# A change to a kernel

A Trainium2 kernel in raw Bass. Each change is traced through the code before it is run; then its result is given, and at the end why.

## The inputs

From the reference program:

~~~python
D_MODEL = 1024
BATCH = 1
SEQ = 256
DEPTH = 2
DEC_BATCH = 1
DEC_SEQ = 64
PAST_LEN = 512
CHUNK = 64
Q_BLOCK = 128
RET_HEADS = 4
RET_DK = D_MODEL // 16
RET_DV = 2 * RET_DK
DIFF_HEADS = 4
DIFF_DH = D_MODEL // 16
DIFF_DV = 2 * DIFF_DH
D_FF = ((8 * D_MODEL // 3 + 255) // 256) * 256
ROPE_THETA = 10000.0
EPS = 1e-6
N_SUB = 3
RET_QK_W = RET_HEADS * RET_DK
RET_V_W = RET_HEADS * RET_DV
DIFF_QK_W = DIFF_HEADS * 2 * DIFF_DH
DIFF_V_W = DIFF_HEADS * DIFF_DV
IN_SIZES = (RET_QK_W, RET_QK_W, RET_V_W, RET_V_W, DIFF_QK_W, DIFF_QK_W, DIFF_V_W)
D_IN = sum(IN_SIZES)
MIX_W = RET_V_W + DIFF_V_W
kernel_name = "hybrid_retention_diffattn_streaming_step"
_drawn_inputs = setup_inputs
def setup_inputs(seed: int = 0) -> dict:
    key = jax.random.key(seed)
    ks = jax.random.split(key, 20)
    f32 = jnp.float32
    nrm = lambda k, shp, s: jax.random.normal(k, shp, f32) * s
    return {
        "x_prompt": nrm(ks[0], (BATCH, SEQ, D_MODEL), 1.0),
        "x_sample": nrm(ks[1], (DEC_BATCH, DEC_SEQ, D_MODEL), 1.0),
        "cache_k": nrm(ks[2], (DEPTH, DEC_BATCH, PAST_LEN, DIFF_HEADS, 2, DIFF_DH), 1.0),
        "cache_v": nrm(ks[3], (DEPTH, DEC_BATCH, PAST_LEN, DIFF_HEADS, DIFF_DV), 1.0),
        "state_ret": nrm(ks[4], (DEPTH, DEC_BATCH, RET_HEADS, RET_DK, RET_DV), 0.5),
        "c_prompt": nrm(ks[5], (BATCH, D_MODEL), 1.0),
        "c_sample": nrm(ks[6], (DEC_BATCH, D_MODEL), 1.0),
        "w_ada": nrm(ks[7], (DEPTH, D_MODEL, N_SUB * 3 * D_MODEL), 0.5 * D_MODEL ** -0.5),
        "b_ada": nrm(ks[8], (DEPTH, N_SUB * 3 * D_MODEL), 0.01),
        "g_norm": 1.0 + nrm(ks[9], (DEPTH, N_SUB, D_MODEL), 0.01),
        "w_ff_up": nrm(ks[10], (DEPTH, 2, D_MODEL, 2 * D_FF), D_MODEL ** -0.5),
        "w_ff_down": nrm(ks[11], (DEPTH, 2, D_FF, D_MODEL), D_FF ** -0.5),
        "w_in": nrm(ks[12], (DEPTH, D_MODEL, D_IN), D_MODEL ** -0.5),
        "w_out": nrm(ks[13], (DEPTH, MIX_W, D_MODEL), MIX_W ** -0.5),
        "g_qk": 1.0 + nrm(ks[14], (DEPTH, 2, DIFF_DH), 0.01),
        "w_lambda": nrm(ks[15], (DEPTH, 4, DIFF_DH), 0.1),
        "g_sub": 1.0 + nrm(ks[16], (DEPTH, DIFF_DV), 0.01),
    }
def setup_inputs(seed=0):
    import zlib
    import numpy as np
    out = dict(_drawn_inputs(seed))
    spreads = {}
    factors = {'g_norm': 4.153, 'g_qk': 5.415, 'w_lambda': 8.0, 'g_sub': 23.549, 'cache_k': 8.0}
    for name, (base, spread) in spreads.items():
        noise = np.random.default_rng([zlib.crc32(name.encode()), seed]).standard_normal(out[name].shape)
        drawn = base * np.exp(spread * noise) if base else spread * noise
        out[name] = __import__('jax').numpy.asarray(drawn.astype(out[name].dtype))
    for name, factor in factors.items():
        out[name] = (out[name] * factor).astype(out[name].dtype)
    return out
~~~

## The kernel

This version passes the check below. Parts that the changes do not touch are left out, as marked.

~~~python
# ... lines 1 to 4 stand in the diff
F32 = mybir.dt.float32
F32R = mybir.dt.float32r
ALU = mybir.AluOpType
ACT = mybir.ActivationFunctionType
AX = mybir.AxisListType
P = 128
EPS = 1e-6
CHUNK = 64
PAST = 512
DEPTH = 2
D = 1024
SEQ = 256
DEC = 64
TOK = SEQ + DEC
KB = D // P
D_FF = 2816
FB = D_FF // P
HEADS = 4
DH = 64
DV = 128
ROWS = [P, P, DEC]
TILE0 = [0, P, SEQ]
GROUPS = [(0, SEQ), (SEQ, TOK)]
UP, DOWN, IN, OUT = FB, KB, 12, 4
S_UP1, S_DOWN1, S_IN, S_OUT = 0, UP, UP + DOWN, UP + DOWN + IN
S_UP2 = S_OUT + OUT
S_DOWN2 = S_UP2 + UP
STEPS = S_DOWN2 + DOWN
# ... lines 33 to 40 stand in the diff
T_MASK, T_RET, T_QDEC, T_KDEC = 1280, 1344, 2368, 2624
T_LAYER = 2636
T_ALL = 2640
NEG = -1e30
def shape_tables():
# ... lines 46 to 64 left out
    for h in range(HEADS):
        t[:, T_RET + 256 * h:T_RET + 256 * h + 256] = np.where(i >= j, np.exp(g[h] * np.maximum(i - j, 0)), 0.0)
        t[:, T_QDEC + 64 * h:T_QDEC + 64 * h + 64] = np.exp(g[h] * (np.arange(64) + 1.0))[None, :]
        for tile in range(3):
            last = SEQ - 1 - tile * P if tile < 2 else DEC - 1
            t[:, T_KDEC + 4 * tile + h] = np.exp(g[h] * (last - np.arange(P))) if tile < 2 else \
                np.where(np.arange(P) < DEC, np.exp(g[h] * (last - np.minimum(np.arange(P), DEC - 1))), 0)
    return t
def layer_tables():
    t = np.zeros((DEPTH, 4), np.float32)
    for l in range(DEPTH):
# ... lines 76 to 78 left out
def encoder(nc, x_prompt, x_sample, cache_k, cache_v, state_ret, c_prompt, c_sample, w_ada, b_ada, g_norm,
# ... lines 80 to 83 left out
    ada_d = w_ada.rearrange("l (k p) n -> l p k n", p=P)
    in_d = w_in.rearrange("l (k p) n -> l p k n", p=P)
# ... lines 86 to 96 left out
    with ExitStack() as ctx:
        def sb(name, shape, dt=F32):
            return ctx.enter_context(nc.sbuf_tensor(name, shape, dt))
        def sem(name):
            return ctx.enter_context(nc.semaphore(name))
# ... lines 102 to 104 left out
        x = sb("x", [P, KB, TOK])
        h_at = (nc.sbuf_base + 31) // 32 * 32
        h_hi = sb("h_hi", [P, KB, TOK], F32R)
        h_lo = sb("h_lo", [P, KB, TOK], F32R)
        tab = sb("tab", [P, T_ALL])
        ident = tab[:, T_ID:T_ID + P]
        ones = sb("ones", [P, P])
# ... lines 112 to 126 left out
        rstd, std = sb("rstd", [P, TOK]), sb("std", [P, TOK])
        eps_col = sb("eps_col", [P, 1])
        minus_half = sb("minus_half", [P, 8])
        t_buf = sb("t_buf", [P, 2, TOK])
        f_buf = sb("f_buf", [P, 2, TOK])
        small = sb("small", [P, 64])
        at = (nc.sbuf_base + 31) // 32 * 32
# ... lines 134 to 141 stand in the diff
        def region(a, b):
            o = used[0]
            used[0] += a * b
# ... lines 145 to 149 left out
        q_t, k_t = region(HEADS, TOK), region(HEADS, TOK)
        rqk_t = region(2 * HEADS, TOK)
# ... lines 152 to 158 left out
        used[0], arena_size = 0, 2 * KB * TOK
        arena = nc.alloc_sbuf_tensor_at("late", [P, arena_size], F32, offset=h_at)
# ... lines 161 to 163 left out
        ps = ctx.enter_context(nc.psum_tensor("ps", [P, 8, 512], F32))
        raw_landed = [sem(f"raw_landed{s}") for s in range(2)]
        hi_ready = sem("hi_ready")
# ... lines 167 to 173 stand in the diff
        const_landed = sem("const_landed")
        passed = sem("passed")
        ones_ready = sem("ones_ready")
# ... lines 177 to 183 left out
        sq_ready = sem("sq_ready")
        sq_used = sem("sq_used")
# ... lines 186 to 195 left out
        cache_landed, values_landed = sem("cache_landed"), sem("values_landed")
# ... lines 197 to 215 left out
        mix_turned, mix_hi, mix_lo = sem("mix_turned"), sem("mix_hi"), sem("mix_lo")
        y_turned, y_copied = sem("y_turned"), sem("y_copied")
        block = ctx.enter_context(nc.Block())
# ... lines 219 to 224 stand in the diff
        def mod_col(g, sub, kind, kb):
            m = (sub * 3 + kind) * KB
            return mod[:, g, bass.ds(m + kb, 1)] if not isinstance(kb, int) else mod[:, g, m + kb:m + kb + 1]
        def block_of(a, i):
            return a[:, i, :] if isinstance(i, int) else a[:, bass.ds(i, 1), :].rearrange("p a b -> p (a b)")
# ... lines 230 to 237 left out
        @block.sync
        def _(sp):
            for dst, src in ((tab[:], tables), (c_rows[0:8, :], c_prompt.rearrange("b (k p) -> (b k) p", p=P)),
                             (c_rows[8:16, :], c_sample.rearrange("b (k p) -> (b k) p", p=P))):
                sp.dma_start(dst, src).then_inc(const_landed, 16)
            for t in range(3):
                src = x_prompt[0, t * P:(t + 1) * P, :] if t < 2 else x_sample[0]
                sp.dma_start(x_nat[0:ROWS[t], t, :], src).then_inc(x_landed, 16)
            def load(l, s, j, parts):
                nn = l * (STEPS // 2) + s // 2 + j
                wait_apart(sp, lo_ready, 4 * nn + 2 * (s % 2) + 2)
                for dst, src in parts:
                    sp.dma_start(raw[s % 2][:, dst[0]:dst[1]].rearrange("p (k c) -> p k c", k=dst[2]), src)\
                        .then_inc(raw_landed[s % 2], 16)
            def load_up(l, f, s, i, j):
                load(l, s, j, [((hf * W_STD, (hf + 1) * W_STD, KB),
                                up_d[l, f, :, :, bass.ds(hf * D_FF + i * P, P)]) for hf in range(2)])
            def load_down(l, f, s, m, j):
# ... lines 256 to 281 stand in the diff
                        (param_rows[0:72, :], b_ada[l].rearrange("(r p) -> r p", p=P)),
                        (param_rows[72:96, :], g_norm[l].rearrange("s (k p) -> (s k) p", p=P)),
                        (lam_rows[:], w_lambda[l].rearrange("a b -> (a b)").partition_broadcast(P)),
                        (gqk_rows[:], g_qk[l].rearrange("a b -> (a b)").partition_broadcast(P)),
# ... lines 286 to 302 stand in the diff
                        sp.dma_start(cache_val, cv_d[l]).then_inc(values_landed, 16)
                        sp.dma_start(state_in[0:DH], st_d[l]).then_inc(values_landed, 16)
# ... lines 305 to 311 stand in the diff
            pe.wait_ge(const_landed, 48)
            pe.transpose(ps[:, 7, 0:16], c_rows[:], ident[0:16, 0:16]).then_inc(c_turned, 1)
# ... lines 314 to 319 left out
            def sum_squares(count, kb, last=None):
                pe.wait_ge(sq_ready, count)
                pe.matmul(ps[:, 6, 0:TOK], ones[:], t_buf[:, kb % 2, :], start=(kb == 0), stop=(kb == KB - 1),
                          skip_group_check=True).then_inc(sq_used, 1)
# ... lines 324 to 330 left out
            def half_ready(l, s, j, hf):
                nn = l * (STEPS // 2) + s // 2 + j
                pe.wait_ge(lo_ready, 4 * nn + 2 * (s % 2) + 5 + hf)
# ... lines 334 to 341 stand in the diff
                mm.then_inc(acc_turned, 1)
            def up_step(l, s, j, first):
                u = s % 2
                banks(l, s, j)
                for hf in range(2):
                    half_ready(l, s, j, hf)
                    for k in range(KB):
                        if first and hf == 0:
                            pe.wait_ge(hl_ready, l * 3 * KB + (0 if s == S_UP1 else 2 * KB) + k + 1)
                        o = hf * W_STD + k * P
                        mm = three(ps[:, 2 * u + hf, 0:TOK], w_hi[u][:, o:o + P], w_lo[u][:, o:o + P],
                                   h_hi[:, k, :], h_lo[:, k, :], k == 0, k == KB - 1)
                mm.then_inc(step_done, 1)
            def down_step(l, s, j, f, first):
                u = s % 2
                banks(l, s, j)
                for hf in range(2):
                    half_ready(l, s, j, hf)
                    for kk in range(FB // 2):
                        k = hf * (FB // 2) + kk
                        if first:
                            pe.wait_ge(g_ready, (l * 2 + f) * FB + k + 3)
                        mm = three(ps[:, 2 * u, 0:TOK], w_hi[u][:, k * P:(k + 1) * P], w_lo[u][:, k * P:(k + 1) * P],
                                   g_hi[:, k, :], g_lo[:, k, :], k == 0, k == FB - 1)
# ... lines 366 to 397 stand in the diff
                    wait_apart(pe, turn_copied, l * 16 + n - 1)
                for b in range(blocks):
# ... lines 400 to 402 left out
            def in_step(l, i):
                s, cb, kh = S_IN + i, i // 2, i % 2
                banks(l, s, 0)
                for hf in range(2):
                    half_ready(l, s, 0, hf)
                    for kk in range(2):
                        k = 4 * kh + 2 * hf + kk
                        if cb == 0:
                            pe.wait_ge(hl_ready, l * 3 * KB + KB + k + 1)
                        o = hf * W_STD + kk * 512
                        for t in range(3):
                            out = ps[0:ROWS[t], 3 * (cb % 2) + t, :]
# ... lines 415 to 420 left out
                mm.then_inc(step_done, 1)
            def scores(l, qt, h, n):
# ... lines 423 to 426 left out
                for c in range(2):
# ... lines 428 to 432 left out
                    else:
                        pe.matmul(ps[0:rows, b + c, :], q, cache_t[cs, h, :], start=True, stop=True)
                        mm = pe.matmul(ps[0:rows, 2 + c, DEC * (n % 2):DEC * (n % 2) + DEC], q,
                                       k_t[cs, h, SEQ:TOK], start=True, stop=True)
# ... lines 437 to 456 left out
            def retention(l):
# ... lines 458 to 463 left out
                for h in range(HEADS):
                    mm = pe.matmul(ps[0:DEC, 4, h * DEC:(h + 1) * DEC], rqk_t[0:DH, HEADS + h, SEQ:TOK],
                                   rqk_t[0:DH, h, SEQ:TOK], start=True, stop=True)
# ... lines 467 to 495 left out
            def out_step(l, i):
# ... lines 497 to 501 left out
                for hf in range(2):
                    half_ready(l, s, 0, hf)
                    for kk in range(4):
                        k = 4 * hf + kk
                        for m in range(2):
                            o = k * 256 + m * P
# ... lines 508 to 518 stand in the diff
                    if i == 3:
                        for t in range(3):
                            wait_apart(pe, nat_ready, l * 9 + t + 1)
# ... lines 522 to 536 left out
                pe.wait_ge(banks_free, l * STEPS + S_OUT + 2)
                wait_apart(pe, values_landed, 32 * l + 32)
                units = [(qt, h) for qt in (1, 0, 2) for h in range(HEADS)]
                scores(l, *units[0], 0)
                for n, (qt, h) in enumerate(units):
                    if n + 1 < len(units):
                        scores(l, *units[n + 1], n + 1)
# ... lines 544 to 553 left out
                ffn(l, 1, S_UP2)
            pe.wait_ge(x_ready, DEPTH * 3 * KB)
# ... lines 556 to 561 left out
        @block.scalar
        def _(act):
# ... lines 564 to 566 left out
            for t in range(3):
                act.wait_ge(x_turned, t + 1)
                for half in range(2):
                    last = act.activation(x[:, 4 * half:4 * half + 4, TILE0[t]:TILE0[t] + ROWS[t]],
                                          ps[:, 2 * t + half, :].rearrange("p (b r) -> p b r", b=4)[:, :, 0:ROWS[t]],
                                          ACT.Copy)
                last.then_inc(x_copied, 1)
            act.wait_ge(x_copied, 3)
            def square(count, kb, u):
                act.activation(t_buf[:, u, :], block_of(x, kb), ACT.Square).then_inc(sq_ready, 1)
            for kb in range(KB):
                if kb >= 2:
                    act.wait_ge(sq_used, kb - 1)
                square(kb, kb, kb % 2)
            def split(l, s, j=0):
                nn = l * (STEPS // 2) + s // 2 + j
                w = half_cols(s)
                act.wait_ge(raw_landed[s % 2], 32 * nn + 32)
                act.wait_ge(step_done, 2 * nn + s % 2 + 1)
                for hf in range(2):
                    act.activation(w_hi[s % 2][:, hf * w:(hf + 1) * w], raw[s % 2][:, hf * w:(hf + 1) * w],
                                   ACT.Copy).then_inc(hi_ready, 1)
            def norm_heads(l, i):
                act.wait_ge(sq_used, ((l * 3 + i) + 1) * KB)
                act.activation(std[:], ps[:, 6, 0:TOK], ACT.Sqrt, bias=eps_col[:]).then_inc(std_ready, 1)
# ... lines 592 to 594 left out
            def silu_up(l, s, j, f, i):
                nn = l * (STEPS // 2) + s // 2 + j
                act.wait_ge(step_done, 2 * nn + s % 2 + 3)
                act.wait_ge(gf_ready, l * 2 * FB + f * FB + i + 2 * j + 1)
                act.activation(t_buf[:, s % 2, :], ps[:, 2 * (s % 2), 0:TOK], ACT.Silu).then_inc(silu_ready, 1)
            def square_down(l, f, m, j=0):
                n = (l * 3 + 2 * f) * KB + m + 2 * j
                act.wait_ge(x_ready, n + 1)
                act.wait_ge(sq_used, KB + n - 1)
                act.activation(t_buf[:, m % 2, :], block_of(x, m + 2 * j), ACT.Square).then_inc(sq_ready, 1)
            def ffn(l, f, s0):
                with act.Fori(0, UP // 2 - 1) as j:
                    for u in range(2):
                        silu_up(l, s0 + u, j, f, u)
                        split(l, s0 + u + 2, j)
                for i in (UP - 2, UP - 1):
                    silu_up(l, s0 + i, 0, f, i)
                    split(l, s0 + i + 2)
                with act.Fori(0, 3) as j:
                    for u in range(2):
                        split_down = s0 + UP + u + 2
                        split(l, split_down, j)
                        square_down(l, f, u, j)
                for m in (6, 7):
                    if f == 0:
                        split(l, s0 + UP + m + 2)
# ... lines 621 to 626 left out
            with act.Fori(0, DEPTH) as l:
                act.wait_ge(lam_sums, l + 1)
                act.activation(lam_s[:, 2:4], lam_s[:, 0:2], ACT.Exp).then_inc(lam_exp, 1)
                split(l, 0)
                split(l, 1)
                norm_heads(l, 0)
                ffn(l, 0, S_UP1)
                norm_heads(l, 1)
                for i in range(IN):
                    n, cb, b = l * STEPS + S_IN + i, i // 2, 3 * ((i // 2) % 2)
# ... lines 637 to 650 left out
                    split(l, S_IN + i + 2)
                    if i % 2 == 0:
                        continue
                    kind = IN_ORDER[cb]
                    act.wait_ge(step_done, n + 3)
                    for t in range(3):
                        src = ps[0:ROWS[t], b + t, :]
                        if kind in (DQ, DK):
                            c = cb * 3 + t
# ... lines 660 to 666 left out
                def exps(n):
# ... lines 668 to 671 left out
                    for c in range(2):
                        bias = small[0:rows, sm + 4 + c:sm + 5 + c]
                        keys = (qt + 1) * P if qt < 2 else PAST
                        last = act.activation(pr[:, c, 0:keys], ps[0:rows, b + c, 0:keys], ACT.Exp, bias=bias,
                                              scale=DH ** -0.5, accum_out=small[0:rows, sm + 8 + c:sm + 9 + c])
                        if qt == 2:
                            last = act.activation(pr[:, c, PAST:PAST + DEC],
# ... lines 679 to 681 left out
                    last.then_inc(exp_ready, 1)
                for n in range(12):
# ... lines 684 to 691 left out
                    last = act.activation(probs_t[:, n % 2, 0:full * rows], ps[:, 6, 0:full * rows], ACT.Copy)
                    if qt == 2:
                        last = act.activation(probs_t[0:DEC, n % 2, full * rows:(full + 1) * rows],
                                              ps[0:DEC, 6, full * rows:(full + 1) * rows], ACT.Copy)
                    last.then_inc(p_copied, 1)
# ... lines 697 to 713 left out
                for i in range(OUT):
                    split(l, S_OUT + i + 2)
                    for m in (2 * i, 2 * i + 1):
                        n = (l * 3 + 1) * KB + m
                        act.wait_ge(x_ready, n + 1)
                        act.wait_ge(sq_used, KB + n - 1)
                        act.activation(t_buf[:, m % 2, :], x[:, m, :], ACT.Square).then_inc(sq_ready, 1)
                norm_heads(l, 2)
                ffn(l, 1, S_UP2)
            for t in range(3):
                act.wait_ge(y_turned, t + 1)
                act.activation(x_nat[0:ROWS[t], t, :], ps[0:ROWS[t], 2 * t:2 * t + 2, :].rearrange("p a b -> p (a b)"),
                               ACT.Copy).then_inc(y_copied, 1)
        @block.vector
# ... lines 728 to 734 stand in the diff
            dve.memset(ones[:], 1.0).then_inc(ones_ready, 1)
            dve.wait_ge(c_silu, 1)
            dve.wait_ge(const_landed, 48)
            def split(l, s, j=0):
                nn = l * (STEPS // 2) + s // 2 + j
                w = half_cols(s)
                for hf in range(2):
                    dve.wait_ge(hi_ready, 4 * nn + 2 * (s % 2) + hf + 1)
# ... lines 743 to 759 stand in the diff
                last.then_inc(ada_used, 1)
# ... lines 761 to 768 stand in the diff
            def finish_mod(m0, m1):
                dve.drain()
                for g in range(2):
                    dve.tensor_tensor(mod[:, g, m0:m1], mod[:, g, m0:m1], bias_t[:, m0:m1], ALU.add)
                dve.drain()
                for sub in range(3):
                    a = (sub * 3 + 1) * KB
                    if m0 <= a < m1:
                        for g in range(2):
                            dve.scalar_tensor_tensor(mod[:, g, a:a + KB], mod[:, g, a:a + KB], 1.0,
                                                     gain_t[:, sub * KB:(sub + 1) * KB], ALU.add, ALU.mult)
                    a += KB
                    if m0 <= a < m1 and sub != 1:
                        dve.tensor_scalar(mod[:, :, a:a + KB], mod[:, :, a:a + KB], 0.5, None, ALU.mult)
                dve.drain()
            def norm(l, i, sub):
# ... lines 785 to 787 left out
                for kb in range(KB):
                    dve.tensor_tensor(t_buf[:, kb % 2, :], x[:, kb, :], rstd[:], ALU.mult)
# ... lines 790 to 792 left out
                    for g, (a, b) in enumerate(GROUPS):
                        last = dve.tensor_scalar(f_buf[:, kb % 2, a:b], t_buf[:, kb % 2, a:b], mod_col(g, sub, 1, kb),
                                                 mod_col(g, sub, 0, kb), ALU.mult, ALU.add)
                    last.then_inc(hf_ready, 1)
            def gate_up(l, s, j, f, i):
                n = l * 2 * FB + f * FB + i + 2 * j
                dve.wait_ge(silu_ready, n + 1)
                dve.wait_ge(g_ready, n + 1)
                dve.tensor_tensor(f_buf[:, s % 2, :], ps[:, 2 * (s % 2) + 1, 0:TOK], t_buf[:, s % 2, :], ALU.mult)\
                    .then_inc(gf_ready, 1)
                dve.drain().then_inc(banks_free, 1)
            def update(l, s, j, bank, sub, m, mj):
                kb = m + mj if not isinstance(mj, int) else m + mj
                for g, (a, b) in enumerate(GROUPS):
                    xa = x[:, kb, a:b] if isinstance(kb, int) else \
                        x[:, bass.ds(kb, 1), a:b].rearrange("p a b -> p (a b)")
                    last = dve.scalar_tensor_tensor(xa, ps[:, bank, a:b], mod_col(g, sub, 2, kb), xa,
                                                    ALU.mult, ALU.add)
                last.then_inc(x_ready, 1)
            def down_evac(l, f, m, j=0):
                s = (S_DOWN1, S_DOWN2)[f] + m
                nn = l * (STEPS // 2) + s // 2 + j
                dve.wait_ge(step_done, 2 * nn + s % 2 + 3)
# ... lines 816 to 853 stand in the diff
                dve.drain()
                dve.tensor_scalar(dst, dst, width * EPS, None, ALU.add).then_inc(var_ready, 1)
                dve.wait_ge(pow_ready, count)
                if factor:
                    dve.tensor_scalar(dst, dst, factor, None, ALU.mult)
                    dve.drain()
            def rotate(dst, src, sin, cosed, interleaved, n):
# ... lines 861 to 863 left out
                else:
                    a, b = (lambda v: v[:, :, 0:32]), (lambda v: v[:, :, 32:64])
# ... lines 866 to 871 stand in the diff
                dve.tensor_tensor(lam_prod[:], lr[:, :, 0, :], lr[:, :, 1, :], ALU.mult)
                dve.drain()
                dve.tensor_reduce(lam_s[:, 0:2], lam_prod[:], AX.X, ALU.add).then_inc(lam_sums, 1)
                dve.tensor_scalar(gsub_c[:], gsub_rows[:], layer_c[:, 1:2], None, ALU.mult)
                for part in range(2):
                    for t in range(3):
                        g = gqk_rows[:, part, :]
                        dve.scalar_tensor_tensor(rope_c[:, part, t, :], tab[:, T_DC + 64 * t:T_DC + 64 * t + 64],
                                                 DH ** 0.5, g, ALU.mult, ALU.mult)
                        for o in range(2):
                            dve.scalar_tensor_tensor(rope_s[:, part, t, 32 * o:32 * o + 32],
                                                     tab[:, T_DS + 64 * t + 32 * o:T_DS + 64 * t + 32 * o + 32],
                                                     DH ** 0.5, g[:, 32 - 32 * o:64 - 32 * o], ALU.mult, ALU.mult)
                dve.wait_ge(param_turned, l + 1)
                dve.tensor_copy(bias_t[:], ps[:, 7, 0:72])
                dve.tensor_scalar(gain_t[:], ps[:, 7, 72:96], D ** 0.5, None, ALU.mult)
                dve.wait_ge(lam_exp, l + 1)
                dve.tensor_tensor(lam_s[:, 4:5], lam_s[:, 3:4], lam_s[:, 2:3], ALU.subtract)
                dve.drain()
# ... lines 891 to 901 stand in the diff
                ffn(l, 0, S_UP1)
                norm(l, 1, 1)
                for i in range(IN):
                    n, cb, b = l * STEPS + S_IN + i, i // 2, 3 * ((i // 2) % 2)
                    split(l, S_IN + i + 2)
# ... lines 907 to 909 left out
                    kind = IN_ORDER[cb]
                    dve.wait_ge(step_done, n + 3)
                    if kind in (DQ, DK):
                        dst, part = (q_nat, 0) if kind == DQ else (k_nat, 1)
                        for t in range(3):
                            rows, c = ROWS[t], cb * 3 + t
# ... lines 916 to 918 left out
                            dve.tensor_tensor(na, ps[0:rows, b + t, :].rearrange("p (n w) -> p n w", n=8),
                                              small[0:rows, 32:40].unsqueeze(2).to_broadcast([rows, 8, DH]), ALU.mult)\
# ... lines 921 to 929 left out
                    elif kind == RQK:
                        for t in range(3):
# ... lines 932 to 935 left out
                            for q in range(2):
# ... lines 937 to 939 left out
                                dve.tensor_tensor(na[:, q], src[:, q], c4, ALU.mult)
# ... lines 941 to 947 left out
                def maxima(n):
# ... lines 949 to 952 left out
                    if qt < 2:
                        m = tab[0:rows, T_MASK:T_MASK + 64].unsqueeze(1).to_broadcast([rows, 2, 64])
                        last = ps[0:rows, b:b + 2, keys - CHUNK:keys]
                        dve.tensor_tensor(last, last, m, ALU.add)
# ... lines 957 to 965 left out
                    dve.tensor_scalar(small[0:rows, sm + 4:sm + 6], small[0:rows, sm:sm + 2], -DH ** -0.5, None,
                                      ALU.mult).then_inc(max_ready, 1)
                for n in range(12):
# ... lines 969 to 982 left out
                    dve.tensor_scalar(rec[:, 1:2], rec[:, 1:2], lam_s[0:rows, 5:6], None, ALU.mult)
                    pr = prob_tile(n, rows)
                    dve.tensor_scalar(pr[:, 0, 0:keys], pr[:, 0, 0:keys], rec[:, 0:1], None, ALU.mult)
                    dve.drain()
                    dve.scalar_tensor_tensor(pr[:, 0, 0:keys], pr[:, 1, 0:keys], rec[:, 1:2], pr[:, 0, 0:keys],
                                             ALU.mult, ALU.add).then_inc(p_ready, 1)
                    if h == HEADS - 1:
                        dve.wait_ge(diff_sq, l * 3 + n // 4 + 1)
                        tile_rstd(l * 12 + 7 + n // 4, small[0:rows, 40:44], nat_b[0:rows, 0, :], HEADS, DV)
                        for hh in range(HEADS):
                            last = dve.scalar_tensor_tensor(
                                q_nat[0:rows, qt, hh * DV:(hh + 1) * DV], ps[0:rows, 7, hh * DV:(hh + 1) * DV],
                                small[0:rows, 40 + hh:41 + hh], gsub_c[0:rows, :], ALU.mult, ALU.mult)
                        last.then_inc(diff_out, 1)
                dve.wait_ge(values_landed, 32 * l + 32)
                for t in range(3):
                    rows = ROWS[t]
                    kd = tab[0:rows, T_KDEC + 4 * t:T_KDEC + 4 * t + 4].unsqueeze(2).to_broadcast([rows, HEADS, DH])
                    last = dve.tensor_tensor(k_dec[0:rows, t, :].rearrange("p (n w) -> p n w", n=HEADS),
                                             rqk_nat[0:rows, t, 256:512].rearrange("p (n w) -> p n w", n=HEADS),
                                             kd, ALU.mult)
                last.then_inc(kdec_ready, 1)
# ... lines 1005 to 1007 left out
                dve.tensor_tensor(pa[:, :, 0:SEQ], ps[:, 0:4, 0:SEQ], rd, ALU.mult)
                dve.tensor_tensor(pa[:, :, SEQ:SEQ + P], ps[:, 0:4, SEQ:SEQ + P], rd[:, :, 0:P], ALU.mult)
                dve.tensor_tensor(att[0:DEC, 0, 1536:1792].rearrange("p (h n) -> p h n", h=HEADS),
                                  ps[0:DEC, 4, 0:4 * DEC].rearrange("p (h n) -> p h n", h=HEADS),
                                  rd[0:DEC, :, 0:DEC], ALU.mult)
                dve.tensor_tensor(q_dec[0:DH], rqk_t[0:DH, 0:HEADS, SEQ:TOK],
                                  tab[0:DH, T_QDEC:T_QDEC + 256].rearrange("p (h n) -> p h n", h=HEADS),
                                  ALU.mult).then_inc(ret_decayed, 1)
                for t in range(3):
# ... lines 1017 to 1019 left out
                    for h in range(HEADS):
                        hv = slice(h * DV, (h + 1) * DV)
                        last = dve.scalar_tensor_tensor(gate_nat[0:rows, t, hv], ps[0:rows, 5 + t, hv],
                                                        small[0:rows, 40 + h:41 + h], gate_nat[0:rows, t, hv],
                                                        ALU.mult, ALU.mult)
                    last.then_inc(ret_out, 1)
                    dve.drain()
                dve.wait_ge(state_done, l + 1)
                for h in range(HEADS):
                    hv = slice(h * DV, (h + 1) * DV)
                    last = dve.scalar_tensor_tensor(state_out[0:DH, 1, hv], state_in[0:DH, h, :], decay64[h],
                                                    ps[0:DH, 1, hv], ALU.mult, ALU.add)
                last.then_inc(state_copied, 1)
# ... lines 1033 to 1039 left out
                for i in range(OUT):
                    s = S_OUT + i
                    dve.wait_ge(step_done, l * STEPS + s + 3)
# ... lines 1043 to 1045 left out
                    split(l, s + 2)
                norm(l, 2, 2)
                ffn(l, 1, S_UP2)
        @block.gpsimd
        def _(pool):
            pool.sem_inc(g_ready, 2)
# ... lines 1052 to 1058 left out
            def split_g(l, f):
                with pool.Fori(0, UP // 2) as j:
# ... lines 1061 to 1073 left out
            with pool.Fori(0, DEPTH) as l:
# ... lines 1075 to 1077 left out
                for c in range(6):
# ... lines 1079 to 1082 left out
                    pool.tensor_tensor(cos_buf[0:rows, c % 2, :].rearrange("p (n w) -> p n w", n=8),
                                       nat_a[0:rows, c % 2, :].rearrange("p (n w) -> p n w", n=8),
                                       rope_c[0:rows, part, t, :].unsqueeze(1).to_broadcast([rows, 8, DH]), ALU.mult)\
# ... lines 1086 to 1108 left out
_OUTS = [(1, SEQ, D), (1, DEC, D), (DEPTH, 1, SEQ, HEADS, 2, DH), (DEPTH, 1, SEQ, HEADS, DV),
         (DEPTH, 1, HEADS, DH, DV), (DEPTH, 1, DEC, HEADS, 2, DH), (DEPTH, 1, DEC, HEADS, DV),
         (DEPTH, 1, HEADS, DH, DV)]
def kernel(**inputs):
    import concourse.bacc as _bacc
    from concourse.bass_utils import run_bass_kernel_spmd as _run
# ... lines 1115 to 1126 left out
~~~

## The check

Each version is built for the chip and then run in the instruction-level simulator with its race detector on. The run must end, and the outputs must be finite and agree with the reference within bounds. A version can fail by a data race, a semaphore race, a deadlock, NaN or inf, wrong values, a read of memory that it has not written, or a refusal by the build. The simulator fills memory that was never written with NaN and refuses most reads of bytes that still belong to an earlier tile.

## Change 1, to the kernel above

~~~diff
--- before.py
+++ after.py
@@ -1,4 +1,4 @@
-from contextlib import ExitStack
+from contextlib import ExitStack, nullcontext
 import concourse.bass as bass
 from concourse import mybir
 import numpy as np
@@ -33,8 +33,7 @@
 W_STD = 8 * P
 W_DOWN = FB // 2 * P
 ADA_BLOCKS = 18
-ADA_TOP = 4
-ADA_UNITS = 4 * ADA_BLOCKS
+ADA_FIRST = 6
 RQK, RV, RG, DQ, DK, DVAL = range(6)
 IN_ORDER = [DK, DQ, DVAL, RQK, RV, RG]
 T_ID, T_DC, T_DS, T_RC, T_RS = 0, 128, 320, 512, 896
@@ -134,8 +133,8 @@
         g_hi = nc.alloc_sbuf_tensor_at("g_hi", [P, FB, TOK], F32R, offset=at)
         g_lo = nc.alloc_sbuf_tensor_at("g_lo", [P, FB, TOK], F32R, offset=at + FB * TOK * 4)
         after_g = at + 2 * FB * TOK * 4
-        ada_raw = [nc.alloc_sbuf_tensor_at(f"ada_raw{s}", [P, 2, 512], F32, offset=after_g + 4096 * s) for s in range(2)]
-        ada_acc = nc.alloc_sbuf_tensor_at("ada_acc", [P, 2, 512], F32, offset=after_g + 8192)
+        ada_raw = [nc.alloc_sbuf_tensor_at(f"ada_raw{s}", [P, 2, 512], F32, offset=after_g + 4096 * s) for s in range(4)]
+        ada_acc = nc.alloc_sbuf_tensor_at("ada_acc", [P, 2, 512], F32, offset=after_g + 4 * 4096)
         arena_size = (nc.sbuf_usable_end - at) // 32 * 8
         arena = early = nc.alloc_sbuf_tensor_at("arena", [P, arena_size], F32, offset=at)
         used = [0]
@@ -167,7 +166,7 @@
         lo_ready = sem("lo_ready")
         step_done = sem("step_done")
         banks_free = sem("banks_free")
-        ada_landed = [sem(f"ada_landed{s}") for s in range(2)]
+        ada_landed = [sem(f"ada_landed{s}") for s in range(4)]
         ada_used = sem("ada_used")
         acc_ready = sem("acc_ready")
         acc_turned = sem("acc_turned")
@@ -219,6 +218,12 @@
         def wait_apart(eng, which, value):
             eng.wait_ge(which, value)
             eng.sem_inc(passed, 1)
+        def ada_plan(f):
+            if f == 0:
+                return [(6, 0), (8, 2)], (11, 5), [(12, 6), (13, 7), (14, 8), (15, 9)]
+            return [(16, 10), (0, 12)], (3, 15), [(4, 16), (5, 17), None, None]
+        def if_next(eng, l, b):
+            return eng.If(l < DEPTH - 1) if b < ADA_FIRST else nullcontext()
         def half_cols(s):
             s %= STEPS
             return W_DOWN if S_DOWN1 <= s < S_IN or s >= S_DOWN2 else W_STD
@@ -256,26 +261,43 @@
                 load(l, s, j, [((hf * W_DOWN, (hf + 1) * W_DOWN, FB // 2),
                                 down_d[l, f, :, hf * (FB // 2):(hf + 1) * (FB // 2), bass.ds(m * P, P)])
                                for hf in range(2)])
-            def load_ada(l, b, u, j=0):
-                v = l * ADA_UNITS + (b + j) * 4 + u
-                sp.wait_ge(ada_used, v + 1)
-                sp.dma_start(ada_raw[u % 2][:], ada_d[l, :, 2 * u:2 * u + 2, bass.ds((b + j) * 512, 512)])\
-                    .then_inc(ada_landed[u % 2], 16)
-            def load_ffn(l, f, s0, ada):
-                with sp.Fori(0, UP // 2) as j:
-                    for u in range(2):
-                        load_up(l, f, s0 + u, 2 * j + u, j)
-                        if ada:
-                            load_ada(l, ADA_TOP, 2 * u, j)
-                            load_ada(l, ADA_TOP, 2 * u + 1, j)
-                with sp.Fori(0, 3) as j:
-                    for u in range(2):
-                        load_down(l, f, s0 + UP + u, 2 * j + u, j)
-                        if ada:
-                            load_ada(l, ADA_TOP + UP // 2, 2 * u, j)
-                            load_ada(l, ADA_TOP + UP // 2, 2 * u + 1, j)
-                for m in (6, 7):
-                    load_down(l, f, s0 + UP + m, m, 0)
+            def load_ada(l, b, place, u, j=0):
+                sp.wait_ge(ada_used, 4 * (ADA_FIRST + l * ADA_BLOCKS + place + j) + u + 1)
+                layer = DEPTH - 1 if b < ADA_FIRST and place >= 0 else l
+                sp.dma_start(ada_raw[u][:], ada_d[layer, :, 2 * u:2 * u + 2, bass.ds((b + j) * 512, 512)])\
+                    .then_inc(ada_landed[u], 16)
+            def load_ffn(l, f, s0):
+                bodies, last_up, downs = ada_plan(f)
+                for (b, place), n0, n in ((bodies[0], 0, 2), (bodies[1], 2, 3)):
+                    with sp.Fori(0, n) as j:
+                        for v in range(4):
+                            load_up(l, f, s0 + 2 + 4 * n0 + v, 2 + 4 * n0 + v + 4 * j, 2 * j)
+                            with if_next(sp, l, b):
+                                load_ada(l, b, place, v, j)
+                def pair(block, load_next):
+                    for v in range(2):
+                        load_next(v)
+                        if block:
+                            with if_next(sp, l, block[0]):
+                                load_ada(l, *block, 2 * v)
+                                load_ada(l, *block, 2 * v + 1)
+                pair(last_up, lambda v: load_down(l, f, s0 + UP + v, v, 0))
+                with sp.Fori(0, 2) as j:
+                    for v in range(2):
+                        load_down(l, f, s0 + UP + 2 + v, 2 + v + 2 * j, j)
+                        with if_next(sp, l, downs[0][0]):
+                            load_ada(l, *downs[0], 2 * v, j)
+                            load_ada(l, *downs[0], 2 * v + 1, j)
+                pair(downs[2], lambda v: load_down(l, f, s0 + UP + 6 + v, 6 + v, 0))
+                pair(downs[3], (lambda v: load_in(l, v)) if f == 0 else (lambda v: None))
+            def load_in(l, i):
+                cb, kh = IN_ORDER[i // 2], i % 2
+                load(l, S_IN + i, 0, [((hf * W_STD, (hf + 1) * W_STD, 2),
+                                       in_d[l, :, 4 * kh + 2 * hf:4 * kh + 2 * hf + 2, cb * 512:cb * 512 + 512])
+                                      for hf in range(2)])
+            for b in range(ADA_FIRST):
+                for u in range(4):
+                    load_ada(0, b, b - ADA_FIRST, u)
             with sp.Fori(0, DEPTH) as l:
                 wait_apart(sp, param_used, l + 1)
                 for dst, src in (
@@ -286,17 +308,14 @@
                         (gsub_rows[:], g_sub[l].partition_broadcast(P)),
                         (layer_c[:], layer_consts[l].partition_broadcast(P))):
                     sp.dma_start(dst, src).then_inc(param_landed, 16)
-                with sp.Fori(0, ADA_TOP) as j:
-                    for u in range(4):
-                        load_ada(l, 0, u, j)
-                load_ffn(l, 0, S_UP1, True)
+                for i in range(2):
+                    load_up(l, 0, S_UP1 + i, i, 0)
+                load_ffn(l, 0, S_UP1)
+                wait_apart(sp, acc_turned, ADA_FIRST + l * ADA_BLOCKS + 10)
                 sp.wait_ge(step_done, l * STEPS + S_IN + 2)
                 sp.dma_start(scratch, ck_d[l]).then_inc(cache_landed, 16)
-                for i in range(IN):
-                    cb, kh = IN_ORDER[i // 2], i % 2
-                    load(l, S_IN + i, 0, [((hf * W_STD, (hf + 1) * W_STD, 2),
-                                           in_d[l, :, 4 * kh + 2 * hf:4 * kh + 2 * hf + 2, cb * 512:cb * 512 + 512])
-                                          for hf in range(2)])
+                for i in range(2, IN):
+                    load_in(l, i)
                 for i in range(OUT):
                     if i == 2:
                         sp.wait_ge(step_done, l * STEPS + S_OUT + 2)
@@ -305,7 +324,9 @@
                     load(l, S_OUT + i, 0, [((hf * W_STD, (hf + 1) * W_STD, 4),
                                             out_d[l, :, 4 * hf:4 * hf + 4, i * 256:i * 256 + 256])
                                            for hf in range(2)])
-                load_ffn(l, 1, S_UP2, False)
+                for i in range(2):
+                    load_up(l, 1, S_UP2 + i, i, 0)
+                load_ffn(l, 1, S_UP2)
         @block.tensor
         def _(pe):
             pe.sem_inc(step_done, 2)
@@ -334,8 +355,8 @@
             def banks(l, s, j):
                 nn = l * (STEPS // 2) + s // 2 + j
                 pe.wait_ge(banks_free, 2 * nn + s % 2 + 1)
-            def turn_acc(l, b, j=0):
-                pe.wait_ge(acc_ready, l * ADA_BLOCKS + b + j + 1)
+            def turn_acc(l, place, j=0):
+                pe.wait_ge(acc_ready, ADA_FIRST + l * ADA_BLOCKS + place + j + 1)
                 for g in range(2):
                     for c in range(4):
                         mm = pe.transpose(ps[:, 4 + g, c * P:(c + 1) * P], ada_acc[:, g, c * P:(c + 1) * P], ident)
@@ -366,32 +387,34 @@
                 mm.then_inc(step_done, 1)
             def ffn(l, f, s0):
                 sq0 = KB + l * 3 * KB + (0 if f == 0 else 2 * KB)
-                up_step(l, s0, 0, True)
-                up_step(l, s0 + 1, 0, False)
-                if f == 0:
-                    turn_acc(l, ADA_TOP)
-                with pe.Fori(0, UP // 2 - 1) as j:
-                    for u in range(2):
-                        up_step(l, s0 + 2 + u, j, False)
-                    if f == 0:
-                        turn_acc(l, ADA_TOP + 1, j)
+                bodies, last_up, downs = ada_plan(f)
+                def turn_next(block, j=0):
+                    if block:
+                        with if_next(pe, l, block[0]):
+                            turn_acc(l, block[1], j)
+                for v in range(4):
+                    up_step(l, s0 + v, 0, v == 0)
+                turn_next(bodies[0])
+                for v in range(4, 8):
+                    up_step(l, s0 + v, 0, False)
+                turn_next(bodies[0], 1)
+                with pe.Fori(0, 3) as j:
+                    for v in range(4):
+                        up_step(l, s0 + 8 + v, 2 * j, False)
+                    turn_next(bodies[1], j)
+                for v in (UP - 2, UP - 1):
+                    up_step(l, s0 + v, 0, False)
+                turn_next(last_up)
                 d0 = s0 + UP
                 down_step(l, d0, 0, f, True)
                 down_step(l, d0 + 1, 0, f, False)
                 sum_squares(sq0 + 1, 0)
-                if f == 0:
-                    turn_acc(l, ADA_TOP + UP // 2)
-                with pe.Fori(0, 2) as j:
-                    for u in range(2):
-                        down_step(l, d0 + 2 + u, j, f, False)
-                        pe.wait_ge(sq_ready, sq0 + 2 + u + 2 * j)
-                        pe.matmul(ps[:, 6, 0:TOK], ones[:], t_buf[:, 1 - u, :], start=False, stop=False,
-                                  skip_group_check=True).then_inc(sq_used, 1)
-                    if f == 0:
-                        turn_acc(l, ADA_TOP + UP // 2 + 1, j)
-                for m in (6, 7):
+                turn_next(downs[0])
+                for m in range(2, KB):
                     down_step(l, d0 + m, 0, f, False)
                     sum_squares(sq0 + m, m - 1)
+                    if m % 2:
+                        turn_next(downs[m // 2])
                 sum_squares(sq0 + KB, KB - 1)
             def turn(l, n, src, rows, parts=P, blocks=4, bank=None):
                 if n >= 2:
@@ -508,11 +531,11 @@
                             mm = three(ps[:, 2 * u + m, 0:TOK], w_hi[u][:, o:o + P], w_lo[u][:, o:o + P],
                                        h_hi[:, k, :], h_lo[:, k, :], k == 0, k == KB - 1)
                 mm.then_inc(step_done, 1)
+            for b in range(ADA_FIRST):
+                turn_acc(0, b - ADA_FIRST)
             with pe.Fori(0, DEPTH) as l:
                 pe.wait_ge(param_landed, 96 * l + 96)
                 pe.transpose(ps[:, 7, 0:96], param_rows[:], ident[0:96, 0:96]).then_inc(param_turned, 1)
-                with pe.Fori(0, ADA_TOP) as j:
-                    turn_acc(l, 0, j)
                 ffn(l, 0, S_UP1)
                 for i in range(IN):
                     in_step(l, i)
@@ -728,7 +751,7 @@
         def _(dve):
             dve.sem_inc(lo_ready, 4)
             dve.sem_inc(banks_free, 2)
-            dve.sem_inc(ada_used, 2)
+            dve.sem_inc(ada_used, 4)
             dve.sem_inc(param_used, 1)
             dve.sem_inc(gf_ready, 2)
             dve.memset(eps_col[:], D * EPS)
@@ -743,17 +766,16 @@
                     cols = slice(hf * w, (hf + 1) * w)
                     dve.tensor_tensor(w_lo[s % 2][:, cols], raw[s % 2][:, cols], w_hi[s % 2][:, cols], ALU.subtract)\
                         .then_inc(lo_ready, 1)
-            def ada_unit(l, b, u, j=0):
-                vv = l * (ADA_UNITS // 2) + (b + j) * 2 + u // 2
-                dve.wait_ge(ada_landed[u % 2], 16 * vv + 16)
+            def ada_unit(l, place, u, j=0):
+                dve.wait_ge(ada_landed[u], 16 * (ADA_FIRST + l * ADA_BLOCKS + place + j) + 16)
                 for kk in range(2):
                     k = 2 * u + kk
                     for g in range(2):
                         c = silu_c[:, 8 * g + k:8 * g + k + 1]
                         if k == 0:
-                            last = dve.tensor_scalar(ada_acc[:, g, :], ada_raw[u % 2][:, kk, :], c, None, ALU.mult)
+                            last = dve.tensor_scalar(ada_acc[:, g, :], ada_raw[u][:, kk, :], c, None, ALU.mult)
                         else:
-                            last = dve.scalar_tensor_tensor(ada_acc[:, g, :], ada_raw[u % 2][:, kk, :], c,
+                            last = dve.scalar_tensor_tensor(ada_acc[:, g, :], ada_raw[u][:, kk, :], c,
                                                             ada_acc[:, g, :], ALU.mult, ALU.add)
                     if kk == 0:
                         dve.drain()
@@ -761,8 +783,8 @@
                 done = dve.drain()
                 if u == 3:
                     done.then_inc(acc_ready, 1)
-            def ada_reduce(l, b, j=0):
-                dve.wait_ge(acc_turned, l * ADA_BLOCKS + b + j + 1)
+            def ada_reduce(l, b, place, j=0):
+                dve.wait_ge(acc_turned, ADA_FIRST + l * ADA_BLOCKS + place + j + 1)
                 for g in range(2):
                     dve.tensor_reduce(mod[:, g, bass.ds((b + j) * 4, 4)],
                                       ps[:, 4 + g, :].rearrange("p (c k) -> p c k", c=4), AX.X, ALU.add)
@@ -816,38 +838,47 @@
                 update(l, s, j, 2 * (s % 2), 2 * f, m, 2 * j)
                 dve.drain().then_inc(banks_free, 1)
             def ffn(l, f, s0):
-                def ada(b, u, j=0):
-                    if f == 0:
-                        ada_unit(l, b, 2 * u, j)
-                        ada_unit(l, b, 2 * u + 1, j)
-                def reduce(b, j=0):
-                    if f == 0:
-                        ada_reduce(l, b, j)
-                with dve.Fori(0, UP // 2 - 1) as j:
-                    for u in range(2):
-                        ada(ADA_TOP, u, j)
-                        gate_up(l, s0 + u, j, f, u)
-                        split(l, s0 + u + 2, j)
-                    reduce(ADA_TOP, j)
+                bodies, last_up, downs = ada_plan(f)
+                def ada(block, units, j=0):
+                    if block:
+                        with if_next(dve, l, block[0]):
+                            for u in units:
+                                ada_unit(l, block[1], u, j)
+                def reduce(block, j=0):
+                    if block:
+                        with if_next(dve, l, block[0]):
+                            ada_reduce(l, *block, j)
+                for block, n0, n in ((bodies[0], 0, 2), (bodies[1], 2, 3)):
+                    with dve.Fori(0, n) as j:
+                        for v in range(4):
+                            i = 4 * n0 + v
+                            ada(block, (v,), j)
+                            gate_up(l, s0 + i, 2 * j, f, i)
+                            split(l, s0 + i + 2, 2 * j)
+                        reduce(block, j)
+                    if f == 1 and n0 == 0:
+                        finish_mod(64, 72)
                 for i in (UP - 2, UP - 1):
-                    ada(ADA_TOP + UP // 2 - 1, i % 2)
+                    ada(last_up, (2 * (i % 2), 2 * (i % 2) + 1))
                     gate_up(l, s0 + i, 0, f, i)
                     split(l, s0 + i + 2)
-                reduce(ADA_TOP + UP // 2 - 1)
-                if f == 0:
-                    finish_mod(16, 48)
-                with dve.Fori(0, 3) as j:
+                reduce(last_up)
+                with dve.Fori(0, 2) as j:
                     for u in range(2):
-                        ada(ADA_TOP + UP // 2, u, j)
+                        ada(downs[0], (2 * u, 2 * u + 1), j)
                         down_evac(l, f, u, j)
                         split(l, s0 + UP + u + 2, j)
-                    reduce(ADA_TOP + UP // 2, j)
+                    reduce(downs[0], j)
+                for m in range(4, KB):
+                    block = downs[m // 2]
+                    ada(block, (2 * (m % 2), 2 * (m % 2) + 1))
+                    down_evac(l, f, m)
+                    if f == 0 or m < 6:
+                        split(l, s0 + UP + m + 2)
+                    if m % 2:
+                        reduce(block)
                 if f == 0:
-                    finish_mod(48, 72)
-                for m in (6, 7):
-                    down_evac(l, f, m)
-                    if f == 0:
-                        split(l, s0 + UP + m + 2)
+                    finish_mod(24, 64)
             def tile_rstd(count, dst, sq, n, width, factor=None):
                 rows = sq.shape[0]
                 dve.tensor_reduce(dst, sq.rearrange("p (n w) -> p n w", n=n), AX.X, ALU.add)
@@ -866,6 +897,10 @@
                 dve.tensor_tensor(a(dst), b(src), a(sin), ALU.mult)
                 dve.tensor_tensor(b(dst), a(src), b(sin), ALU.mult)
                 dve.drain()
+            for b in range(ADA_FIRST):
+                for u in range(4):
+                    ada_unit(0, b - ADA_FIRST, u)
+                ada_reduce(0, b, b - ADA_FIRST)
             with dve.Fori(0, DEPTH) as l:
                 dve.wait_ge(param_landed, 96 * l + 96)
                 lr = lam_rows[:].rearrange("p (a b c) -> p a b c", a=2, b=2)
@@ -891,11 +926,7 @@
                 dve.tensor_tensor(lam_s[:, 5:6], lam_s[:, 4:5], layer_c[:, 0:1], ALU.subtract)
                 dve.drain()
                 dve.drain().then_inc(param_used, 1)
-                with dve.Fori(0, ADA_TOP) as j:
-                    for u in range(4):
-                        ada_unit(l, 0, u, j)
-                    ada_reduce(l, 0, j)
-                finish_mod(0, 16)
+                finish_mod(0, 24)
                 split(l, 0)
                 split(l, 1)
                 norm(l, 0, 0)
~~~

### Trace

1. Hunks in order.
 - Import: adds `nullcontext`.
 - Constants: `ADA_FIRST = 6` replaces `ADA_TOP` and `ADA_UNITS`.
 - Buffers: `ada_raw` grows from two to four slots of 4096 B, and `ada_acc` moves to `after_g + 16384`.
 - Semaphores: four `ada_landed`.
 - New `ada_plan` and `if_next`.
 - SP: new load order, prelude loads of blocks 0..5, two `load_in` moved earlier, a new wait on `acc_turned`.
 - PE: `turn_acc` by place (banks 4, 5), `ffn` rebuilt, prelude turns.
 - DVE: `ada_used` starts at 4, new unit and reduce indices, `ffn` rebuilt, `finish_mod` ranges 0..24, 24..64 and 64..72.

2. Does the plan cover every block once? For f=0: bodies give 6,7 (places 0,1) and 8,9,10 (2..4); `last_up` is 11 (5); the DVE and SP loop on `downs[0]` gives 12,13 (6,7); then 14 (8) and 15 (9). PE takes 13 as `downs[1]`, place 7, which matches. For f=1: 16,17 (10,11), then 0,1,2 (12..14), 3 (15), 4,5 (16,17). That is 18 places a layer. Blocks below 6 run under `eng.If(l < DEPTH - 1)` on SP, PE and DVE alike, so the three agree on layer 1, where nothing follows the skipped places.

3. Semaphore counts. Let G = 6 + 18l + place + j.
 - SP waits `ada_used` at 4G+u+1. The counter starts at 4 and gains one per unit, so unit (G-1,u) leaves 4+4(G-1)+u+1 = 4G+u+1. The slot is free exactly then. G=0 needs 1..4 and passes.
 - DVE waits `ada_landed[u]` at 16G+16. One load per G is in flight on each semaphore, so the full 16 means landed, as the Trainium skill's DMA page requires.
 - `acc_ready` and `acc_turned` both wait G+1. Prelude places -6..-1 give G 0..5. Layer 1 starts at G=24, after layer 0's 6..23. All agree.

4. Which layer is loaded? `layer = DEPTH - 1 if b < ADA_FIRST and place >= 0 else l`: the prelude has a negative place and takes layer 0; the If body takes layer 1. Correct for DEPTH 2.

5. `mod` contents. Blocks 0..5 fill columns 0..24, all of sub 0. During f=1, `update` reads sub 2's gate, columns 64..72, so the early write hits no live column. Sub 0's last reader is `down_evac` of f=0, earlier on the same engine. `finish_mod(0, 24)` runs after the new `bias_t` and `gain_t`. `finish_mod(24, 64)` scales 32..40 and 56..64 and halves nothing (sub 1 is excluded, 64 is not below 64). `finish_mod(64, 72)` halves the sub 2 gate, after blocks 16 and 17 and before the first f=1 down evacuation. Each column is finished once.

6. Does any engine wait in a circle in the up phase? SP issues steps 0,1, then step 2 (waits split 0), ada(6,0), step 3, ada(6,1), step 4 (waits split 2, from DVE v=0), ada(6,2), step 5 (split 3), ada(6,3). DVE v=0 needs ada(6,0), already issued; v=2 needs ada(6,2), behind split 2; v=3 needs ada(6,3), behind split 3 from v=1. PE runs steps 0..3 and turns block 6; `acc_ready` comes from unit 3, before `gate_up` of step 3. DVE's reduce comes after split 5, which needs only load 5 and step 3. It closes. The body with n0=2 covers steps 8..19 on DVE and loads 10..21; `2 * j` in `nn` advances four steps, and s0 is 0 or 46, both even. PE covers 8..19 in three trips, then 20, 21. `gate_up` counts i+4j. All match ACT's unchanged 20 plus 2.

7. Down phase. Loads 22 and 23 go with block 11 (waiting splits 20 and 21, done at DVE i=18,19). Loads 24..27 go with 12,13; 28,29 with 14; `load_in` 0,1 (steps 30,31) with 15. At m=6 DVE wants ada(15,0), behind load 30, which waits split 28, done at m=4. At m=7 ada(15,2) is behind split 29, done at m=5. PE turns block 15 before its last `sum_squares`, while `acc_ready` comes at the start of DVE's m=7. No cycle. `sum_squares(sq0 + m, m - 1)` reproduces the old count, and `kb % 2` equals the old `1 - u`.

8. PSUM banks 4 and 5. The x transposes also use them, and ACT copies them out. The prelude turns now precede the parameter transpose; the lost `param_landed` wait came only from SP's DMAs, gated by an initial increment, so it ordered nothing against ACT. Whatever closes this stands in left-out lines 314 to 330. At f=0's end, in step 2 writes banks 3..5; its `banks` wait needs a DVE increment after the reduce of block 15. At f=1, block 16's turn follows `acc_ready`, which DVE gives after its reads of `ps[0:rows, 5 + t, hv]` and after the out steps. Ordered.

9. Arena reuse after f=0: the cache DMA into `scratch` may overlay `ada_raw` or `ada_acc`. SP now does `wait_apart(sp, acc_turned, ADA_FIRST + l * ADA_BLOCKS + 10)`, meaning block 15 is turned, hence all units read and `ada_acc` read. The `step_done` wait shows that PE's down steps, which read g, are over. ACT's writes there follow in steps, later in PE order. Closed.

10. Arena reuse before f=1: new DMAs write `ada_raw` while attention buffers might still be read. The first is behind load S_UP2+2, which waits split S_UP2, done by DVE after out step 2. That puts PE, ACT and DVE attention reads behind it. Are output DMAs from the arena (state, k, v) finished? `gate_up` waits `g_ready` at n+1 with 2 preset, so steps 0 and 1 of f=1 do not wait for Pool's new splits. The issue and completion lines of those output DMAs, and the region layout, are left out. This stays open, with no fault in print.

11. Space: the ada end rises 8192 B to `at` + 56320 + 20480 = `at` + 76800. The Trainium skill gives about 208 KiB usable. Several allocations before `at` are left out, so no total forms. The arena already ran from `at` to `sbuf_usable_end`.

12. Operands: `ada_raw[u]` keeps shape and dtype; new code adds no instruction kind beyond the `If`. Every `ada_raw[u]` is loaded before its unit by the landed wait.

13. Weighing: counts, blocks, modulation columns and the order of waits all agree for first, middle and last trips. The riskiest new access is the f=1 `load_ada` into the arena tail, closed for compute engines by the `lo_ready` wait in `load`, and not visibly for output DMAs. Space is a second, unseen risk. The forecast is a pass, with a data race the likeliest alternative.

Verdict before the run: it passes the check (chance of passing: 69 in 100).

### Result

The version passed the check.

## Why change 1 passed

A near version failed with a data race:

~~~text
RaceCondition: Single-core race (core 0)
WRITE(arena_56) without proper synchronization with prior op READ(ada_acc_55) which is PE instruction #1746, but this WRITE is only synchronized with PE instructions through #1744. The current op is SDMA packets on HWDGE queue of SP (qSPDynamicHW) engines 0,1,2,3,4,5,6,7,8,9,10,11,12,13,14,15 (#140 on engine 0).
Prior Instruction I-3434 :  PE Matmult wait:S[acc_ready]>=R[PE_tmp_3431] out=[dt.float32@ps_set+2048:[[4096, 128], [1, 128]]] in=[dt.float32@tab_set:[[2640, 128], [1, 128]], dt.float32@ada_acc_55_set:[[1024, 128], [1, 128]]] start_tensor_calc=True stop_tensor_calc=True is_transpose=True tile_size=(128, 128) tile_position=(0, 0) 
[cut]
~~~

From that version to this one:

~~~diff
--- before.py
+++ after.py
@@ -312,6 +312,6 @@
                     load_up(l, 0, S_UP1 + i, i, 0)
                 load_ffn(l, 0, S_UP1)
-                wait_apart(sp, step_done, l * STEPS + S_IN + 2)
-                sp.wait_ge(ada_used, 4 * (ADA_FIRST + l * ADA_BLOCKS + 10) + 4)
+                wait_apart(sp, acc_turned, ADA_FIRST + l * ADA_BLOCKS + 10)
+                sp.wait_ge(step_done, l * STEPS + S_IN + 2)
                 sp.dma_start(scratch, ck_d[l]).then_inc(cache_landed, 16)
                 for i in range(2, IN):
~~~

The change moves block 15's turn behind the layer's last first-half down step. On PE, `down_step` for m=7 comes first, then `sum_squares`, then `turn_next(downs[3])`, which reads `ada_acc`. A `step_done` wait for `S_IN + 2` (initial 2 plus 30 steps) can therefore be met before that read. In the kernel before the change every turn preceded down steps 6 and 7, so the same `step_done` wait covered it.

The near version added `ada_used` at 4·(16+18l)+4. For layer 0 this is 68, the initial 4 plus 64 units. It shows that DVE finished its units, and says nothing of PE's transposes of block 15. Its message agrees: a DMA on SP's queue writes the arena, the prior READ is a PE transpose of `ada_acc` waiting on `acc_ready`, and its output offset 2048 is bank 4. The DMA is likely `sp.dma_start(scratch, ck_d[l])`; the layout of `scratch` is not printed. PE was ordered only through #1744, two instructions earlier, likely the down step's last matmul with `sum_squares` between.

`wait_apart(sp, acc_turned, ADA_FIRST + l * ADA_BLOCKS + 10)` waits for 16+18l, exactly block 15's turn. The rule, from the message and code: a DMA may overwrite bytes last read by another engine only after a semaphore raised by that last reader or by something ordered after it.

The trace in hindsight. The forecast was right. Step 9 decided it: it took the `acc_turned` wait with `+ 10` (block 15 is place 9) as proof that block 15 is turned and `ada_acc` read, which is the line whose lack made the near version race. It did not say that `step_done` alone falls short there. Steps 8, 10 and 11 rested partly on left-out lines: the start of PE's program, the output DMAs and the allocations. The check settles those doubts: in the simulator only, no race on banks 4 and 5 and none between output DMAs and the new loads; by the build, space enough. Chip behaviour was not run.

To carry over. When a change moves the last reader of a buffer later in one engine's program, recount whether the DMA that reuses those bytes waits on a semaphore raised by this reader or by something ordered after it, since the writer's or an earlier step's count can be met first.
